# A change to a kernel

A Trainium2 kernel in raw Bass. Each change is traced through the code before it is run; then its result is given, and at the end why.

## The inputs

From the reference program:

~~~python
D_MODEL = 1024
BATCH = 1
SEQ = 1024
DEPTH = 1
PLE_DIM = 256
D_POOL = D_MODEL // 2
POOL_WINDOWS = (2, 4, 8, 16)
N_POOL_GROUPS = len(POOL_WINDOWS)
POOL_GROUP_DIM = D_POOL // N_POOL_GROUPS
SB_HEADS = 8
SB_HEAD_DIM = 64
D_SB = SB_HEADS * SB_HEAD_DIM
Q_BLOCK = 128
D_FF = ((8 * D_MODEL // 3 + 255) // 256) * 256
D_IN = D_POOL + 3 * D_SB + 2 * D_MODEL
RMS_EPS = 1e-6
ML_H = 4
ML_HD = D_MODEL // 8
ML_W = ML_H * ML_HD
ML_CONV = 4
ML_CHUNK = 64
ATT_H = 8
ATT_KV = 2
ATT_HD = 64
ATT_W = ATT_H * ATT_HD
WINDOW = 128
ATT_BLOCK = WINDOW
ROPE_THETA = 10000.0
MIX_W = ML_W + ATT_W
IN_COLS = 4 * ML_W + 2 * ML_H + ATT_W + 2 * ATT_KV * ATT_HD
D_FF_2 = 2816
FFN_CONV = 3
N_MOD = 6
_drawn_inputs = setup_inputs
def setup_inputs(seed=0):
    out = dict(first_inputs(seed))
    for name, value in second_inputs(seed + 1).items():
        if name != "x":
            out[name + "_2"] = value
    return out
def setup_inputs(seed=0):
    import zlib
    import numpy as np
    out = dict(_drawn_inputs(seed))
    spreads = {}
    factors = {'norm_mix': 4.479,
     'pool_scale': 6.354,
     'norm_ffn': 4.471,
     'norm_ple': 200.0,
     'norm_final': 2.759,
     'pre_mix_g_2': 3.991,
     'ml_conv_b_2': 64.0,
     'ml_i_b_2': 200.0,
     'ml_norm_g_2': 24.983,
     'attn_sinks_2': 51.912,
     'attn_norm_g_2': 15.416,
     'post_mix_g_2': 10.343,
     'pre_ffn_g_2': 2.919,
     'ffn_conv_b_2': 7.697,
     'post_ffn_g_2': 11.192}
    for name, (base, spread) in spreads.items():
        noise = np.random.default_rng([zlib.crc32(name.encode()), seed]).standard_normal(out[name].shape)
        drawn = base * np.exp(spread * noise) if base else spread * noise
        out[name] = __import__('jax').numpy.asarray(drawn.astype(out[name].dtype))
    for name, factor in factors.items():
        out[name] = (out[name] * factor).astype(out[name].dtype)
    return out
~~~

## The kernel

This version passes the check below. Parts that the changes do not touch are left out, as marked.

~~~python
from contextlib import ExitStack
import numpy as np
import concourse.bass as bass
from concourse import mybir
F32 = mybir.dt.float32
F32R = mybir.dt.float32r
BF16 = mybir.dt.bfloat16
ACT = mybir.ActivationFunctionType
ALU = mybir.AluOpType
AX = mybir.AxisListType
P = 128
T = 1024
D = 1024
KD = D // P
NB = T // P
HALF = 512
NH = T // HALF
EPS = 1e-6
# ... lines 19 to 26 left out
AT_H, AT_KV, AT_DIM = 8, 2, 64
# ... lines 28 to 33 left out
    at = 0
# ... lines 35 to 49 left out
def constants():
# ... lines 51 to 55 left out
    put("ones", np.ones((P, P), np.float32))
    k2 = np.arange(2 * P)[None, :]
    masks = np.where(j >= p, NEG, 0.0).astype(np.float32)
    half = AT_DIM // 2
# ... lines 60 to 70 left out
    inv = (np.float32(10000.0) ** (-np.arange(half, dtype=np.float32) / np.float32(half))).astype(np.float32)
    ang = (np.arange(T, dtype=np.float32)[None, :] * inv[:, None]).astype(np.float32).astype(np.float64)
# ... lines 73 to 75 left out
SHARED = {name: place for place, names in {
    "sigmoids": ("fail", "beta"),
    "weights": ("weight_hi", "y_part"),
# ... lines 79 to 85 stand in the diff
    "mixed_hi": ("ya_hi", "pl_hi"),
    "ffn_hi": ("p_hi", "hid_hi", "ffn_in"),
    "ml_act": ("ml_inv", "num_sq", "inter_out", "k_tok", "d"),
# ... lines 89 to 91 left out
    "modulation": ("ada", "mod", "gain"),
    "gating_v": ("gate", "gate_scaled", "up", "pg", "pg_emb", "g_a", "g_b"),
    "ml_small": ("ml_ss_scaled", "ml_scale", "ml_den"),
    "at_small": ("o_den", "row_max", "at_max", "sink", "neg_max", "prob_t", "o_tok", "o_normed", "o_out"),
    "u_steps": ("u_sum", "u_mean", "u_zero", "u", "u_centred", "pooled"),
    "branches": ("by_a", "by_b", "merged"),
    "rotated": ("rot_sin", "q_at", "k_both"),
    "tap": ("conv_zero", "ffn_zero", "conv", "ffn_conv", "ffn_prod", "early_gated", "h_early"),
    "normed_sum": ("y_normed", "x_final", "y_add"),
    "normed_sum_g": ("y_normed_g", "x_mid_g", "x_out_g"),
}.items() for name in names}
class Signals:
    def __init__(self, nc, stack, known):
        self.nc, self.stack, self.known = nc, stack, known
        self.sems, self.value = {}, {}
        self.at = {}
# ... lines 108 to 113 left out
    def of(self, name, key, by=1):
        place, sem = self.sem(name)
        self.value[place] += by
        assert (name, key) not in self.at, (name, key)
        self.at[name, key] = self.value[place]
        return sem, by
class Await:
    def __init__(self, signals, engine):
        self.signals, self.engine, self.past = signals, engine, {}
    def wait_ge(self, name, key):
        place, sem = self.signals.sem(name)
        known = self.signals.known
        value = known[name, key] if known else 1
        if self.past.get(place, 0) < value:
            self.past[place] = value
            self.engine.wait_ge(sem, value)
    def own(self, name):
        place, sem = self.signals.sem(name)
        value = self.signals.value[place]
        if self.past.get(place, 0) < value:
            self.past[place] = value
            self.engine.wait_ge(sem, value)
class Pairs:
    def __init__(self, mem):
        self.mem, self.n, self.place, self.emptied = mem, 0, {}, [()] * 4
    def take(self, use, emptied):
        i = self.n % 4
        self.n += 1
        self.place[use] = i
        before, self.emptied[i] = self.emptied[i], emptied
        return before
    def begin(self, n, emptied):
        self.n, self.emptied = n, list(emptied)
    def whole(self, use):
        i = self.place[use]
        return self.mem[:, 2 * i:2 * i + 2, :].rearrange("p a b -> p (a b)")
    def half(self, use, n):
        return self.mem[:, 2 * self.place[use] + n, :]
# ... lines 152 to 155 left out
        for part in range(3):
# ... lines 157 to 197 left out
        for g, par, before in ((1, 0, False), (1, 0, True), (1, 1, False), (1, 1, True), (0, 0, False), (0, 1, False)):
# ... lines 199 to 201 left out
CHUNKS = mixing_chunks()
# ... lines 203 to 206 left out
    return max(i for i, (j, par, g, before, _, first, _) in enumerate(CHUNKS) if fits(j, par, g, first // 4))
def quad_where(fits):
    return max(q for q, (j, par, g, _) in enumerate(QUADS) if fits(j, par, g))
# ... lines 210 to 212 left out
def two_blocks(nc, io, known=None):
    with ExitStack() as ctx:
        S = Signals(nc, ctx, known)
# ... lines 216 to 224 left out
        mod = sb("mod", [P, 6 * KD])
        gain = sb("gain", [P, 4 * KD])
        w_raw = sb("w_raw", [P, 2, 1024])
        w_hi = sb("w_hi", [P, 2, 1024], F32R)
        w_lo = sb("w_lo", [P, 2, 1024], F32R)
        tmp = sb("tmp_mem", [P, 2, T])
        norm_row = sb("norm_row", [P, T])
        h_hi = sb("h_hi", [P, KD, T], F32R)
        h_lo = sb("h_lo", [P, KD, T], F32R)
        eps_col = sb("eps_col", [P, 2])
        psum = ctx.enter_context(nc.psum_tensor("psum_mem", [P, 8, HALF], F32))
        pairs = Pairs(psum)
        first = ExitStack()
# ... lines 238 to 305 left out
        at = ExitStack()
# ... lines 307 to 334 left out
        BESIDE = (GATES,) + tuple(range(16))
        def steps_beside(at_step):
            return 3 if at_step < NB else 2
# ... lines 338 to 345 stand in the diff
        with ExitStack() as xs:
            next_row = sb_in(xs, "next_row", [P, T])
            x_mid = sb_in(xs, "x_mid", [P, KD, T])
            plain_back = sb_in(xs, "plain_row_back", [P, T])
        with ExitStack() as ff:
            ffn_in = [sb_in(ff, f"ffn_conv_in{i}", [P, FP + T]) for i in range(2)]
# ... lines 352 to 362 left out
        def const(name, n=P, rows=P):
            return consts[0:rows, CONST[name]:CONST[name] + n]
        def vec(name, i=0, n=1):
            return vecs[:, VEC[name] + i:VEC[name] + i + n]
        def half_of(n):
            return slice(n * HALF, (n + 1) * HALF)
        def head_rows(par):
            return slice(64 * par, 64 * par + 64)
        def block_of(b):
            return slice(b * P, (b + 1) * P)
# ... lines 373 to 376 left out
        unit_end = {}
# ... lines 378 to 383 left out
        def tensor(e):
            w = Await(S, e)
            taken = [0]
            def take(name):
                n = taken[0]
                assert units[n][0] == name, (n, units[n][0], name)
                taken[0] = n + 1
                return n
            def h_rhs(stage, ks=range(KD), low=lambda k: "h_lo"):
                return [(h_hi[:, k, :], h_lo[:, k, :], (("h_hi", (stage, k)), (low(k), (stage, k)))) for k in ks]
            def keep_clock(out, n):
                for _ in range(n):
                    e.matmul(out[:, 0:P], const("ones"), const("ident"), start=True, stop=True, skip_group_check=True)
            def project(use, n, rhs, emptied, blocks=range(KD), beside=0):
# ... lines 398 to 401 left out
                for at, b in enumerate(blocks):
                    high, low = w_hi[:, i, block_of(b)], w_lo[:, i, block_of(b)]
                    x_high, x_low, events = rhs[at]
                    for event in events:
                        w.wait_ge(*event)
                    for part, (wt, x) in enumerate(((high, x_high), (high, x_low), (low, x_high))):
                        w.wait_ge("w_lo" if part == 2 else "w_hi", n)
                        for half in range(NH):
                            made = e.matmul(pairs.half(use, half), wt, x[:, half_of(half)],
                                            start=at == 0 and part == 0, stop=at == len(rhs) - 1 and part == 2,
                                            skip_group_check=True)
# ... lines 413 to 416 left out
            def one(name, use, rhs, emptied, blocks=range(KD)):
                for _ in project(use, take(name), rhs, emptied, blocks):
                    pass
            def two(names, uses, rhs, emptied, beside=0):
                steps = [project(use, take(name), rhs, until, beside=beside if use is uses[0] else 0)
                         for name, use, until in zip(names, uses, emptied)]
                for _ in range(KD - TAIL):
                    for s in steps:
                        next(s)
                for s in steps:
                    for _ in s:
                        pass
            def sum_partitions(stage, row, emptied, event=None, beside=0):
                use = ("sum", stage)
                for before in pairs.take(use, emptied):
                    w.wait_ge(*before)
                keep_clock(pairs.half(use, 0), beside)
                if event:
                    w.wait_ge(*event)
                for half in range(NH):
                    e.matmul(pairs.half(use, half), const("ones"), row[:, half_of(half)], start=True, stop=True,
                             skip_group_check=True).then_inc(*S.of("sum", (stage, half)))
# ... lines 439 to 456 left out
            def qkv_steps(j):
                for part in range(3):
                    n = take("w_qkv")
                    i = n % 2
                    for half in range(NH):
# ... lines 462 to 467 left out
                        for k in range(KD):
                            high, low = w_hi[:, i, block_of(k)], w_lo[:, i, block_of(k)]
# ... lines 470 to 472 left out
                            made = e.matmul(out, low, h_hi[:, k, cols], start=False, stop=k == KD - 1,
                                            skip_group_check=True)
# ... lines 475 to 482 left out
            def score(i):
                j, par, g, before, n, first, blocks = CHUNKS[i]
# ... lines 485 to 703 left out
            def attend_mix(n, g, filler):
# ... lines 705 to 707 left out
                for hp in range(HG // 2):
# ... lines 709 to 725 left out
                    for hh in range(2):
                        h = g * HG + 2 * hp + hh
                        for kb in kbs:
                            vb = (k0 // P + kb) * P + g * AT_DIM
                            made = e.matmul(bank(4)[:, h * AT_DIM:(h + 1) * AT_DIM],
                                            prob_t[hp][:, hh * 2 * P + kb * P:hh * 2 * P + (kb + 1) * P],
                                            v_at[:, vb:vb + AT_DIM], start=kb == 0, stop=kb == kbs[-1],
                                            skip_group_check=True)
# ... lines 734 to 748 left out
            steps = [(n, g) for n in range(NB) for g in range(AT_KV)]
# ... lines 750 to 829 left out
            def chunk_out(c):
# ... lines 831 to 835 left out
                for h in range(ML_H):
                    made = turn(bank(5)[:, block_of(h)], h_norm[c % 2][:, h, :])
                made.then_inc(*S.of("h_turned", c))
            order = (4, 5, 6, 7, 0, 1, 2, 3)
            rhs_out = [(h_hi[:, k, :], h_lo[:, k, :],
                        (("h_hi", ("ml", 7)), ("h_lo_g", ("ml", 7))) if k < 4 else
                        (("h_hi", ("back", k - 4)), ("h_lo", ("back", k - 4)))) for k in order]
# ... lines 843 to 853 left out
            rows_out = [project(("out2", m), take("w_out2"), rhs_out, (("y_scaled", m),), order) for m in range(2)]
            for _ in range(4):
                next(rows_out[0])
            chunk_out(NB - 1)
            for _ in range(4):
                next(rows_out[1])
# ... lines 860 to 892 stand in the diff
                cols = half_of(half)
                if half == 1:
                    w.wait_ge("inv_m", ("ffn2", 0))
                    keep_clock(bank(SUM_BANK), CLOCK_END)
                w.wait_ge("row_g", ("ffn2", 6, half))
                e.matmul(bank(SUM_BANK), const("ones"), norm_row[:, cols], start=True, stop=False, skip_group_check=True)
                w.wait_ge("square", ("ffn2", 7, half))
                e.matmul(bank(SUM_BANK), const("ones"), tmp[:, 0, cols], start=False, stop=True,
                         skip_group_check=True).then_inc(*S.of("sum", ("ffn2", half)))
            for i in range(4):
                for event in pairs.take(("end", i), ()):
                    w.wait_ge(*event)
            rhs_end = hidden("b", N_GROUPS - 1, hid_hi_b, hid_lo_b)
            ends = [take("w_down2") for _ in range(2)]
            for half in range(NH):
                for m in range(KD):
                    n, at = ends[m // 4], half * KD + m
                    i = n % 2
                    if at >= END_BANKS:
                        w.wait_ge("y_add", (N_GROUPS - 1, (at - END_BANKS) % KD, (at - END_BANKS) // KD))
                    for k, (x_high, x_low, events) in enumerate(rhs_end):
                        b = (m % 4) * FFN_GROUP + k
                        for event in events:
                            w.wait_ge(*event)
                        high, low = w_hi[:, i, block_of(b)], w_lo[:, i, block_of(b)]
                        for part, (wt, x) in enumerate(((high, x_high), (high, x_low), (low, x_high))):
                            w.wait_ge("w_lo" if part == 2 else "w_hi", n)
                            made = e.matmul(end_bank(half, m), wt, x[:, half_of(half)], start=k == 0 and part == 0,
                                            stop=k == FFN_GROUP - 1 and part == 2, skip_group_check=True)
# ... lines 922 to 927 left out
        def added(stage, k):
            return ("row_v" if k >= KD - 2 or stage == "a" else "row_g"), (stage, k)
        def scalar(e):
# ... lines 931 to 941 left out
            def unit():
                taken[0] += 1
                ahead(1)
            def logarithms():
                e.preload_act_table_set("natural_log_exp_and_others")
            def square(stage, k, out, in_, scale=1.0):
                e.activation(out, in_, ACT.Square, bias=0.0, scale=scale).then_inc(*S.of("square", (stage, k)))
            def inverse(stage, row, t, sums=None, eps=0):
                logarithms()
                for half in range(NH):
                    cols = half_of(half)
                    r = row[:, cols]
                    w.wait_ge("sum", (stage, half) if sums is None else (stage, sums, half))
                    e.activation(r, pairs.half(("sum", stage), half), ACT.Ln, bias=eps_col[:, eps:eps + 1],
                                 scale=1.0 / D).then_inc(*S.of("inv", (stage, half, "ln")))
                    w.own("inv")
                    e.activation(r, r, ACT.Exp, bias=0.0, scale=-0.5).then_inc(*S.of("inv", (stage, half, "exp")))
                    w.own("inv")
                    e.activation(t[:, cols], r, ACT.Square, bias=0.0,
                                 scale=(0.5 / D) ** 0.5).then_inc(*S.of("inv", (stage, half, "square")))
# ... lines 962 to 1016 left out
            for i in range(len(CHUNKS) + MIX_AFTER + 5):
# ... lines 1018 to 1035 left out
                if 0 <= i - 2 < len(CHUNKS):
                    t = i - 2
                    n, blocks, q = CHUNKS[t][4], CHUNKS[t][6], t // 4
# ... lines 1039 to 1313 left out
            steps = [(n, g) for n in range(NB) for g in range(AT_KV)]
# ... lines 1315 to 1394 left out
            for c in range(NB):
# ... lines 1396 to 1409 left out
                if c == EARLY:
                    for _ in filler:
                        pass
                    ahead(2)
                    attention_back(0)
                if c in OPENED:
# ... lines 1416 to 1420 left out
                    logarithms()
# ... lines 1422 to 1431 left out
            chunk_out(NB - 1)
            w.wait_ge("state", (7, 3))
            w.wait_ge("h_lo_g", ("ml", 7))
# ... lines 1435 to 1478 stand in the diff
                    for i in range(g * FFN_GROUP, (g + 1) * FFN_GROUP):
# ... lines 1480 to 1486 stand in the diff
                            if n == 0:
                                s = tmp[:, i % 2, :]
                                w.wait_ge("ffn_conv", (i, 0))
# ... lines 1490 to 1493 left out
                        e.copy(hid_hi_b[g % 2][:, i % FFN_GROUP, :], tmp[:, i % 2, :]).then_inc(
                            *S.of("hid_hi", ("b", i)))
                if g > 0:
                    for half in range(2):
                        unit()
# ... lines 1499 to 1505 stand in the diff
                w.wait_ge("y_add", (N_GROUPS - 1, m, half))
                if half == 0 and m in (1, 2):
                    w.wait_ge("hid_lo", ("b", KF - 3 + m))
                elif m >= 3:
                    w.wait_ge("row_g", ("ffn2", m - 2, half))
                e.activation(norm_row[:, cols] if m == 0 else tmp[:, (m - 1) % 2, cols], y[:, m, cols], ACT.Square,
                             bias=0.0, scale=1.0).then_inc(*S.of("square", ("ffn2", m, half)))
            def end_inverse(half):
                r = norm_row[:, half_of(half)]
                w.wait_ge("sum", ("ffn2", half))
                e.activation(r, bank(SUM_BANK), ACT.Ln, bias=eps_col[:, 0:1],
                             scale=1.0 / D).then_inc(*S.of("inv", ("ffn2", half, "ln")))
                w.own("inv")
                e.activation(r, r, ACT.Exp, bias=0.0, scale=-0.5).then_inc(*S.of("inv", ("ffn2", half, "exp")))
                w.own("inv")
                e.activation(tmp[:, 1, half_of(half)], r, ACT.Square, bias=0.0,
                             scale=(0.5 / D) ** 0.5).then_inc(*S.of("inv", ("ffn2", half, "square")))
            def end_norm(half):
                w.wait_ge("inv_v", ("ffn2", half))
                w.wait_ge("y_add", (N_GROUPS - 1, KD - 1, half))
                e.copy(bank(NORM_BANKS[half]), norm_row[:, half_of(half)]).then_inc(*S.of("end_norm", half))
            def end_gain(half, m):
                w.own("square")
                e.activation(y[:, m, half_of(half)], y[:, m, half_of(half)], ACT.Copy, bias=0.0,
                             scale=gain[:, 3 * KD + m:3 * KD + m + 1]).then_inc(*S.of("y_scaled2", (m, half)))
            logarithms()
# ... lines 1532 to 1547 left out
        def vector(e):
            w = Await(S, e)
            def inverse(stage, row, t, eps=EPS):
                for half in range(NH):
                    cols, v = half_of(half), pairs.half(("sum", stage), half)
                    w.wait_ge("inv", (stage, half, "square"))
                    e.scalar_tensor_tensor(out=t[:, cols], in0=v, scalar=D * eps, in1=t[:, cols], op0=ALU.add,
                                           op1=ALU.mult).then_inc(*S.of("inv_m", (stage, half)))
                    w.own("inv_m")
                    e.scalar_tensor_tensor(out=row[:, cols], in0=t[:, cols], scalar=1.5, in1=row[:, cols],
                                           op0=ALU.subtract, op1=ALU.mult,
                                           reverse0=True).then_inc(*S.of("inv_v", (stage, half)))
            def add_square(stage, k, row, t):
                w.wait_ge("square", (stage, k))
                if stage != "a":
                    w.wait_ge(*added(stage, k - 1))
                elif k == 1:
                    w.wait_ge("square", (stage, 0))
                else:
                    w.own("row_v")
                e.tensor_tensor(row, row, t, ALU.add).then_inc(*S.of("row_v", (stage, k)))
# ... lines 1569 to 1823 left out
                e.tensor_tensor(mod[:, cols], pairs.whole(("mod", part))[:, 0:KD], vec("b_ada", part * KD, KD),
                                ALU.add).then_inc(*S.of("mod", part))
# ... lines 1826 to 1912 left out
            def normed_to_h(stage, x, row, gains, shifts):
                def low(k):
                    w.wait_ge("h_hi", (stage, k))
                    e.scalar_tensor_tensor(out=h_lo[:, k, :], in0=tmp[:, k % 2, :], scalar=shifts(k),
                                           in1=h_hi[:, k, :].bitcast(F32), op0=ALU.add,
                                           op1=ALU.subtract).then_inc(*S.of("h_lo", (stage, k)))
                w.own("inv_v")
                for k in range(KD):
                    if k >= 2:
                        w.own("h_lo")
                    e.scalar_tensor_tensor(out=tmp[:, k % 2, :], in0=x[:, k, :], scalar=gains(k), in1=row[:, :],
                                           op0=ALU.mult, op1=ALU.mult).then_inc(*S.of("normed", (stage, k)))
                    if k > 0:
                        low(k - 1)
                low(KD - 1)
# ... lines 1928 to 2095 left out
            steps = [(n, g) for n in range(NB) for g in range(AT_KV)]
# ... lines 2097 to 2202 left out
            def attention_back(j):
                w.wait_ge("h_hi", ("back", j))
                e.tensor_tensor(h_lo[:, 4 + j, :], tmp[:, j % 2, :], h_hi[:, 4 + j, :].bitcast(F32),
                                ALU.subtract).then_inc(*S.of("h_lo", ("back", j)))
# ... lines 2207 to 2231 left out
            w.wait_ge("h_hi", ("ml", 7))
            w.wait_ge("h_lo_g", ("ml", 7))
            for m in range(KD):
# ... lines 2235 to 2263 stand in the diff
                e.memset(ffn_in[n][:, 0:FP], 0.0).then_inc(*S.of("ffn_zero", n))
            w.own("ffn_zero")
            for g in range(N_GROUPS + 1):
                if g < N_GROUPS:
                    for i in range(g * FFN_GROUP, (g + 1) * FFN_GROUP):
                        s = tmp[:, i % 2, :]
                        for n, (c, dst) in enumerate(((i, s), (KF + i, ffn_value[:, :]))):
                            w.wait_ge("ffn_in", (i, n))
                            if n == 0:
                                if i >= 2:
# ... lines 2274 to 2280 stand in the diff
                                 vec("ffn_conv_b", c), "ffn_conv", (i, n))
                        w.wait_ge("gelu", i)
                        w.own("ffn_conv")
# ... lines 2284 to 2287 left out
                        e.tensor_tensor(hid_lo_b[g % 2][:, i % FFN_GROUP, :], s,
                                        hid_hi_b[g % 2][:, i % FFN_GROUP, :].bitcast(F32),
                                        ALU.subtract).then_inc(*S.of("hid_lo", ("b", i)))
                if 1 < g < N_GROUPS:
                    for m in range(KD):
                        w.wait_ge("full", ("w_down2", g - 1, m))
                        w.wait_ge("y_first", (0, m))
                        w.own("y_add")
                        e.tensor_tensor(y[:, m, :], y[:, m, :], pairs.whole(("w_down2", g - 1, m)),
                                        ALU.add).then_inc(*S.of("y_add", (g - 1, m)))
            def end_add(half, m):
                cols = half_of(half)
                w.wait_ge("full", ("w_down2", N_GROUPS - 1, m, half))
                w.own("y_add")
                e.tensor_tensor(y[:, m, cols], y[:, m, cols], end_bank(half, m),
                                ALU.add).then_inc(*S.of("y_add", (N_GROUPS - 1, m, half)))
            def end_inverse(half):
                t, r = tmp[:, 1, half_of(half)], norm_row[:, half_of(half)]
                w.wait_ge("inv", ("ffn2", half, "square"))
                e.scalar_tensor_tensor(out=t, in0=bank(SUM_BANK), scalar=D * EPS, in1=t, op0=ALU.add,
                                       op1=ALU.mult).then_inc(*S.of("inv_m", ("ffn2", half)))
                w.own("inv_m")
                e.scalar_tensor_tensor(out=r, in0=t, scalar=1.5, in1=r, op0=ALU.subtract, op1=ALU.mult,
                                       reverse0=True).then_inc(*S.of("inv_v", ("ffn2", half)))
# ... lines 2312 to 2336 left out
        def gpsimd(e):
# ... lines 2338 to 2349 left out
            def unit():
                taken[0] += 1
                ahead(1)
            def add_square(stage, k, row, t):
                w.wait_ge("square", (stage, k))
                w.wait_ge(*(("square", (stage, 0)) if k == 1 else added(stage, k - 1)))
                e.tensor_tensor(row, row, t, ALU.add).then_inc(*S.of("row_g", (stage, k)))
# ... lines 2357 to 2499 left out
            def chunk_out(c):
                w.wait_ge("h_hi", ("ml", c))
                e.tensor_tensor(h_lo[:, 0:ML_H, block_of(c)], h_norm[c % 2][:, :, :],
                                h_hi[:, 0:ML_H, block_of(c)].bitcast(F32),
                                ALU.subtract).then_inc(*S.of("h_lo_g", ("ml", c)))
            def early_out(h):
                w.wait_ge("h_hi", ("early", h))
                e.tensor_tensor(h_lo[:, h, 0:EARLY * P], q_ml[h][:, 0:EARLY * P],
                                h_hi[:, h, 0:EARLY * P].bitcast(F32),
                                ALU.subtract).then_inc(*S.of("h_lo_g", ("early", h)))
            chunk_scores(0)
            for c in range(NB):
# ... lines 2512 to 2520 left out
                    chunk_out(c - 1)
                if c == EARLY + 1:
                    for h in range(ML_H):
# ... lines 2524 to 2547 stand in the diff
                if g < N_GROUPS:
                    for i in range(g * FFN_GROUP, (g + 1) * FFN_GROUP):
                        if i > 0:
# ... lines 2551 to 2555 left out
            for half in range(NH):
                cols = half_of(half)
                for m in range(1, KD - 1):
                    w.wait_ge("square", ("ffn2", m, half))
                    if m > 1:
                        w.own("row_g")
                    else:
                        w.wait_ge("square", ("ffn2", 0, half))
                    e.tensor_tensor(norm_row[:, cols], norm_row[:, cols], tmp[:, (m - 1) % 2, cols],
                                    ALU.add).then_inc(*S.of("row_g", ("ffn2", m, half)))
            for half in range(NH):
                cols = half_of(half)
                w.wait_ge("inv_v", ("ffn2", half))
                for k in END_POOL[half]:
                    w.wait_ge("y_scaled2", (k, half))
                    e.tensor_tensor(y[:, k, cols], y[:, k, cols], norm_row[:, cols],
                                    ALU.mult).then_inc(*S.of("y_normed_g", ("x_out_g", k, half)))
                    w.wait_ge(f"in_x{k}", "last")
                    w.own("y_normed_g")
                    e.tensor_tensor(x_last[:, k, cols], x_last[:, k, cols], y[:, k, cols],
                                    ALU.add).then_inc(*S.of("x_out_g", (k, half)))
        def sync(e):
# ... lines 2578 to 2587 left out
            def unit(n=1):
                taken[0] += n
                ahead(1)
# ... lines 2591 to 2737 left out
            def attention_back(j):
                if j >= 2:
                    w.wait_ge("h_hi", ("back", j - 2))
                    w.wait_ge("h_lo", ("back", j - 2))
# ... lines 2742 to 2759 left out
            w.wait_ge("h_lo", ("back", 3))
            e.dma_start(plain_back[:, :], io["row_park"]).then_inc(*S.of("in_row", 0, 16))
            for m in range(KD):
                unit()
                for k in range(2 * m, min(2 * m + 2, KD)):
                    e.dma_start(x_mid[:, k, :], io["x_park"][k]).then_inc(*S.of(f"in_x{k}", "mid", 16))
# ... lines 2766 to 2772 stand in the diff
                    for i in range(g * FFN_GROUP, (g + 1) * FFN_GROUP):
                        if i > 0:
                            unit()
# ... lines 2776 to 2779 left out
            for k in range(KD):
                w.wait_ge(f"parked{k}", "mid")
            w.wait_ge("full", ("w_down2", N_GROUPS - 2, KD - 1))
            w.wait_ge("hid_lo", ("b", KF - 1 - FFN_GROUP))
            for k in range(KD):
                e.dma_start(x_last[:, k, :], io["x_park"][k]).then_inc(*S.of(f"in_x{k}", "last", 16))
            for half in range(NH):
                for k in range(KD):
                    w.wait_ge("x_out_g" if k in END_POOL[half] else "x_out", (k, half))
                    e.dma_start(io["out"][k][:, half_of(half)],
                                x_last[:, k, half_of(half)]).then_inc(*S.of("out", (k, half), 16))
# ... lines 2791 to 2798 left out
def stripes(w, first=0, last=None, k=KD, m=1):
    w = w[:, first:last]
# ... lines 2801 to 2833 left out
    for name, key in (("norm_mix", "norm_mix"), ("norm_ffn", "norm_ffn"), ("norm_ple", "norm_ple"),
                      ("norm_final", "norm_final"), ("pool_scale", "pool_scale"), ("pre_mix_g", "pre_mix_g_2"),
                      ("ml_conv_w", "ml_conv_w_2"), ("ml_conv_b", "ml_conv_b_2"), ("ml_norm_g", "ml_norm_g_2"),
                      ("attn_norm_g", "attn_norm_g_2"), ("post_mix_g", "post_mix_g_2"),
                      ("pre_ffn_g", "pre_ffn_g_2"), ("ffn_conv_w", "ffn_conv_w_2"), ("ffn_conv_b", "ffn_conv_b_2"),
                      ("post_ffn_g", "post_ffn_g_2"), ("b_ada", "b_ada_2"), ("c", "c_2")):
# ... lines 2840 to 2865 left out
~~~

## The check

Each version is built for the chip and then run in the instruction-level simulator with its race detector on. The run must end, and the outputs must be finite and agree with the reference within bounds. A version can fail by a data race, a semaphore race, a deadlock, NaN or inf, wrong values, a read of memory that it has not written, or a refusal by the build. The simulator fills memory that was never written with NaN and refuses most reads of bytes that still belong to an earlier tile.

## Change 1, to the kernel above

~~~diff
--- before.py
+++ after.py
@@ -79,7 +79,7 @@
     "weight_lows": ("weight_lo", "y"),
     "yb_low": ("yb_lo",),
     "rope_in": ("v_at", "v_at_raw"),
-    "y_scaled": ("y_first", "y_scaled2", "end_norm"),
+    "y_scaled": ("y_first", "norm_copy", "y_scaled2", "end_norm"),
     "gate_sig": ("c_silu", "emb", "pg_sig", "silu", "g_sig", "gelu"),
     "vg_out": ("vg_raw",),
     "prob": ("prob_t_a", "sink_exp", "o_scale"),
@@ -338,8 +338,11 @@
         STEPS_FIRST, STEPS_BETWEEN, STEPS_CHUNK = 4, 8, 4
         OPENED = (2, 2, 4, 5)
         GATED_FROM = OPENED
-        CLOCK_VALUES, CLOCK_NORM, CLOCK_CHUNK, CLOCK_SQUARE, CLOCK_END = 5, 38, (11, 18, 24), 15, 11
+        CLOCK_VALUES, CLOCK_NORM, CLOCK_CHUNK, CLOCK_END = 5, 38, (11, 18, 24), 11
         EARLY = 5
+        MID_POOL = (2, 5, 7)
+        def summed(k):
+            return "x_mid_g" if k in MID_POOL else "x_mid"
         FP = FFN_CONV - 1
         ys = ExitStack()
         y = sb_in(ys, "y_mem", [P, KD, T])
@@ -860,33 +863,92 @@
             for row in rows_out:
                 for _ in row:
                     pass
-            for m in range(2, KD):
+            for m in range(2, 6):
                 one("w_out2", ("out2", m), rhs_out, (("y_scaled", m),), order)
                 if m == 2:
                     w.wait_ge("in_row", 0)
                     sum_partitions("plain", plain_back, (("inv_m", ("plain", 1)),))
-            use = ("sum", "mid")
-            for event in pairs.take(use, (("inv_m", ("mid", 1)),)):
+            def halved(use, n, half, rhs, blocks=range(KD)):
+                i, cols = n % 2, half_of(half)
+                for at, b in enumerate(blocks):
+                    high, low = w_hi[:, i, block_of(b)], w_lo[:, i, block_of(b)]
+                    x_high, x_low, events = rhs(at, half)
+                    for event in events:
+                        w.wait_ge(*event)
+                    for part, (wt, x) in enumerate(((high, x_high), (high, x_low), (low, x_high))):
+                        w.wait_ge("w_lo" if part == 2 else "w_hi", n)
+                        made = e.matmul(pairs.half(use, half), wt, x[:, cols], start=at == 0 and part == 0,
+                                        stop=at == KD - 1 and part == 2, skip_group_check=True)
+                    if at == KD - 1:
+                        made.then_inc(*S.of("full", use + (half,)))
+                    yield
+                unit_end[n] = ("full", use + (half,))
+            def add_up(use, half, row, first, last):
+                made = e.matmul(pairs.half(use, half), const("ones"), row[:, half_of(half)], start=first, stop=last,
+                                skip_group_check=True)
+                if last:
+                    made.then_inc(*S.of("sum", (use[1], half)))
+            ends = [take("w_out2") for _ in range(2)]
+            sum_out, sum_mid = ("sum", "out2"), ("sum", "mid")
+            for m in (6, 7):
+                for event in pairs.take(("out2", m), (("y_scaled", (7, 1)), ("x_mid", (6, 1)))):
+                    w.wait_ge(*event)
+            for event in pairs.take(sum_mid, (("normed", ("ffn2", 7, 1)),)):
                 w.wait_ge(*event)
-            sum_partitions("out2", norm_row, (("inv_m", ("out2", 1)),), ("row_v", ("out2", 7)))
-            keep_clock(pairs.half(use, 0), CLOCK_NORM)
-            w.wait_ge("y_scaled", 7)
-            for k in range(KD):
-                if k == 1:
-                    keep_clock(pairs.half(("out2", 7), 0), CLOCK_SQUARE)
-                w.wait_ge("square", ("mid", k))
-                for half in range(NH):
-                    e.matmul(pairs.half(use, half), const("ones"), tmp[:, (k + 1) % 2, half_of(half)], start=k == 0,
-                             stop=k == KD - 1, skip_group_check=True).then_inc(*S.of("sum", ("mid", k, half)))
+            for event in pairs.take(sum_out, (("x_mid", (6, 1)),)):
+                w.wait_ge(*event)
+            def rhs_half(at, half):
+                return rhs_out[at]
+            for m in (6, 7):
+                for _ in halved(("out2", m), ends[m - 6], 0, rhs_half, order):
+                    pass
+            row = halved(("out2", 6), ends[0], 1, rhs_half, order)
+            for at in range(KD):
+                next(row)
+                if at == 2:
+                    w.wait_ge("row_g", ("out2", 5))
+                    add_up(sum_out, 0, norm_row, True, False)
+                    w.wait_ge("square", ("out2", 6, 0))
+                    add_up(sum_out, 0, tmp[:, 0, :], False, False)
+                elif at == 3:
+                    w.wait_ge("square", ("out2", 7, 0))
+                    add_up(sum_out, 0, tmp[:, 1, :], False, True)
+            for _ in row:
+                pass
+            for _ in halved(("out2", 7), ends[1], 1, rhs_half, order):
+                pass
+            add_up(sum_out, 1, norm_row, True, False)
+            w.wait_ge("square", ("out2", 6, 1))
+            add_up(sum_out, 1, tmp[:, 0, :], False, False)
+            w.wait_ge("square", ("out2", 7, 1))
+            add_up(sum_out, 1, tmp[:, 1, :], False, True)
+            for half in range(NH):
+                for k in range(KD):
+                    w.wait_ge("square", ("mid", k, half))
+                    add_up(sum_mid, half, y[:, k, :], k == 0, k == KD - 1)
+            h_ffn2 = [(h_hi[:, k, :], h_lo[:, k, :],
+                       (("h_hi", ("ffn2", k, 1)), ("h_lo", ("ffn2", k, 1)))) for k in range(KD)]
             for g in range(N_GROUPS + 1):
                 if g < N_GROUPS:
                     for i in range(g * FFN_GROUP, (g + 1) * FFN_GROUP):
                         if i == 0:
-                            two(("w_gate2", "w_up2"), (("gate2", 0), ("up2", 0)), h_rhs("ffn2"),
-                                ((("ffn_in", (0, 0)),), (("ffn_in", (0, 1)),)), CLOCK_NORM)
+                            firsts = [(("gate2", 0), take("w_gate2")), (("up2", 0), take("w_up2"))]
+                            for n, (use, _) in enumerate(firsts):
+                                for event in pairs.take(use, (("ffn_in", (0, n)),)):
+                                    w.wait_ge(*event)
+                            for half in range(NH):
+                                steps = [halved(use, n, half, lambda k, half: (
+                                    h_hi[:, k, :], h_lo[:, k, :],
+                                    (("h_hi", ("ffn2", k, half)), ("h_lo", ("ffn2", k, half))))) for use, n in firsts]
+                                for _ in range(KD):
+                                    for s in steps:
+                                        next(s)
+                                for s in steps:
+                                    for _ in s:
+                                        pass
                         else:
-                            one("w_gate2", ("gate2", i), h_rhs("ffn2"), (("ffn_in", (i, 0)),))
-                            one("w_up2", ("up2", i), h_rhs("ffn2"), (("ffn_in", (i, 1)),))
+                            one("w_gate2", ("gate2", i), h_ffn2, (("ffn_in", (i, 0)),))
+                            one("w_up2", ("up2", i), h_ffn2, (("ffn_in", (i, 1)),))
                 if 0 < g < N_GROUPS:
                     down(g - 1, "w_down2", hidden("b", g - 1, hid_hi_b, hid_lo_b), "y_first" if g == 1 else "y_add")
             def end_sum(half):
@@ -1435,44 +1497,84 @@
             w.wait_ge("h_lo", ("back", 3))
             w.wait_ge("intra", (7, 1))
             w.wait_ge("h_turned", 7)
-            for m in range(KD):
-                unit()
-                out = pairs.whole(("out2", m))
-                w.wait_ge("full", ("out2", m))
+            def out_row(m, half=None):
+                whole = half is None
+                cols = slice(0, T) if whole else half_of(half)
+                out = pairs.whole(("out2", m)) if whole else pairs.half(("out2", m), half)
+                key = m if whole else (m, half)
+                w.wait_ge("full", ("out2", m) if whole else ("out2", m, half))
                 if m >= 3:
-                    w.wait_ge(*added("out2", m - 2))
+                    w.wait_ge(*added("out2", min(m - 2, 5)))
                 if m == 4:
                     w.wait_ge("inv_v", ("plain", 1))
-                square("out2", m, norm_row[:, :] if m == 0 else tmp[:, m % 2, :], out)
-                e.activation(y[:, m, :], out, ACT.Copy, bias=0.0,
-                             scale=gain[:, KD + m:KD + m + 1]).then_inc(*S.of("y_scaled", m))
+                e.activation(norm_row[:, cols] if m == 0 else tmp[:, m % 2, cols], out, ACT.Square, bias=0.0,
+                             scale=1.0).then_inc(*S.of("square", ("out2", m) if whole else ("out2", m, half)))
+                e.activation(y[:, m, cols], out, ACT.Copy, bias=0.0,
+                             scale=gain[:, KD + m:KD + m + 1]).then_inc(*S.of("y_scaled", key))
+            for m in range(6):
+                unit()
+                out_row(m)
                 if m == 2:
                     w.wait_ge(*added("out2", 2))
                     inverse("plain", plain_back, tmp[:, 0, :])
-            w.wait_ge("row_v", ("out2", 6))
-            inverse("out2", norm_row, tmp[:, 0, :])
-            for k in range(KD):
-                w.wait_ge("x_mid_g" if k % 3 == 2 else "x_mid", k)
-                if k == 0:
-                    w.wait_ge("row_v", ("out2", 7))
-                elif k == 1:
-                    w.wait_ge("inv_v", ("out2", 1))
-                else:
-                    w.wait_ge("sum", ("mid", k - 2, 1))
-                square("mid", k, tmp[:, (k + 1) % 2, :], x_mid[:, k, :])
+            def inverse_half(stage, half, row, t):
+                cols = half_of(half)
+                r = row[:, cols]
+                w.wait_ge("sum", (stage, half))
+                e.activation(r, pairs.half(("sum", stage), half), ACT.Ln, bias=eps_col[:, 0:1],
+                             scale=1.0 / D).then_inc(*S.of("inv", (stage, half, "ln")))
+                w.own("inv")
+                e.activation(r, r, ACT.Exp, bias=0.0, scale=-0.5).then_inc(*S.of("inv", (stage, half, "exp")))
+                w.own("inv")
+                e.activation(t[:, cols], r, ACT.Square, bias=0.0,
+                             scale=(0.5 / D) ** 0.5).then_inc(*S.of("inv", (stage, half, "square")))
+            def norm_to_sbuf(half):
+                w.wait_ge("inv_v", ("out2", half))
+                e.copy(norm_row[:, half_of(half)], pairs.half(("sum", "out2"), half)).then_inc(*S.of("norm_copy", half))
+            def mid_square(k, half):
+                w.wait_ge(summed(k), (k, half))
+                e.activation(y[:, k, half_of(half)], x_mid[:, k, half_of(half)], ACT.Square, bias=0.0,
+                             scale=1.0).then_inc(*S.of("square", ("mid", k, half)))
+            def h_row(k, half):
+                cols = half_of(half)
+                w.wait_ge("normed", ("ffn2", k, half))
+                w.wait_ge("full", ("out2", KD - 1, 1))
+                e.activation(h_hi[:, k, cols], tmp[:, k % 2, cols], ACT.Identity,
+                             bias=mod[:, 3 * KD + k:3 * KD + k + 1], scale=1.0).then_inc(*S.of("h_hi", ("ffn2", k, half)))
+            unit()
+            logarithms()
+            out_row(6, 0)
+            out_row(7, 0)
+            inverse_half("out2", 0, norm_row, tmp[:, 0, :])
+            out_row(6, 1)
+            norm_to_sbuf(0)
+            unit()
+            mid_square(0, 0)
+            mid_square(1, 0)
+            out_row(7, 1)
+            mid_square(2, 0)
+            inverse_half("out2", 1, norm_row, tmp[:, 0, :])
+            mid_square(3, 0)
+            mid_square(4, 0)
+            norm_to_sbuf(1)
             ahead(2)
-            w.wait_ge("sum", ("mid", 6, 1))
-            inverse("mid", next_row, tmp[:, 1, :], sums=7)
-            for k in range(KD):
-                w.wait_ge("normed", ("ffn2", k))
-                w.wait_ge("full", ("out2", KD - 1))
-                e.activation(h_hi[:, k, :], tmp[:, k % 2, :], ACT.Identity, bias=mod[:, 3 * KD + k:3 * KD + k + 1],
-                             scale=1.0).then_inc(*S.of("h_hi", ("ffn2", k)))
+            for k in (6, 5, 7):
+                mid_square(k, 0)
+            mid_square(0, 1)
+            mid_square(1, 1)
+            inverse_half("mid", 0, next_row, tmp[:, 1, :])
+            for k in (3, 2, 4, 6, 5, 7):
+                mid_square(k, 1)
+            for half in range(NH):
+                for k in range(KD):
+                    h_row(k, half)
+                    if half == 0 and k == 3:
+                        inverse_half("mid", 1, next_row, tmp[:, 1, :])
             taken[0] += 2
             ahead(1)
             for k in range(KD):
                 w.wait_ge(f"parked{k}", "mid")
-            w.wait_ge("h_lo", ("ffn2", KD - 1))
+            w.wait_ge("h_lo", ("ffn2", KD - 1, 1))
             w.wait_ge("ffn_zero", 1)
             for g in range(N_GROUPS + 1):
                 if g < N_GROUPS:
@@ -1480,7 +1582,7 @@
                         for n, name in enumerate(("gate2", "up2")):
                             if i > 0:
                                 unit()
-                            w.wait_ge("full", (name, i))
+                            w.wait_ge("full", (name, i) if i > 0 else (name, 0, 1))
                             if i > 0:
                                 w.wait_ge("ffn_conv", (i - 1, n))
                             e.copy(ffn_in[n][:, FP:], pairs.whole((name, i))).then_inc(*S.of("ffn_in", (i, n)))
@@ -1499,7 +1601,7 @@
                         for m in range(4 * half, 4 * half + 4):
                             if g == 1:
                                 w.wait_ge("full", ("w_down2", 0, m))
-                                w.wait_ge("x_mid_g" if m % 3 == 2 else "x_mid", m)
+                                w.wait_ge("sum", ("mid", 1))
                                 e.copy(y[:, m, :], pairs.whole(("w_down2", 0, m))).then_inc(*S.of("y_first", (0, m)))
             def end_square(half, m):
                 cols = half_of(half)
@@ -2235,29 +2337,54 @@
                 if m == 0:
                     inverse("plain", plain_back, tmp[:, 0, :])
                     w.own("inv_v")
-                if m >= 6:
-                    add_square("out2", m, norm_row[:, :], tmp[:, m % 2, :])
                 w.wait_ge(f"in_x{m}", "mid")
                 e.scalar_tensor_tensor(out=x_mid[:, m, :], in0=x_mid[:, m, :], scalar=vec("norm_final", m),
                                        in1=plain_back[:, :], op0=ALU.mult, op1=ALU.mult).then_inc(*S.of("x_final", m))
-            def normed_sum(x, y_name, x_name):
+            def inverse_half(stage, half, row, t):
+                cols, v = half_of(half), pairs.half(("sum", stage), half)
+                w.wait_ge("inv", (stage, half, "square"))
+                e.scalar_tensor_tensor(out=t[:, cols], in0=v, scalar=D * EPS, in1=t[:, cols], op0=ALU.add,
+                                       op1=ALU.mult).then_inc(*S.of("inv_m", (stage, half)))
+                w.own("inv_m")
+                e.scalar_tensor_tensor(out=v, in0=t[:, cols], scalar=1.5, in1=row[:, cols], op0=ALU.subtract,
+                                       op1=ALU.mult, reverse0=True).then_inc(*S.of("inv_v", (stage, half)))
                 w.own("inv_v")
+            def normed_sum(half):
+                cols, norm = half_of(half), pairs.half(("sum", "out2"), half)
+                w.wait_ge("y_scaled", (7, half))
                 w.own("x_final")
+                for i, k in enumerate(k for k in range(KD) if k not in MID_POOL):
+                    t = pairs.half(("out2", 6 + i % 2), half)
+                    e.tensor_tensor(t, y[:, k, cols], norm, ALU.mult).then_inc(*S.of("y_normed", (k, half)))
+                    w.own("y_normed")
+                    e.tensor_tensor(x_mid[:, k, cols], x_mid[:, k, cols], t, ALU.add).then_inc(*S.of("x_mid", (k, half)))
+            def normed_to_ffn(half):
+                cols, norm = half_of(half), pairs.half(("sum", "mid"), half)
+                def low(k):
+                    w.wait_ge("h_hi", ("ffn2", k, half))
+                    e.scalar_tensor_tensor(out=h_lo[:, k, cols], in0=tmp[:, k % 2, cols],
+                                           scalar=mod[:, 3 * KD + k:3 * KD + k + 1],
+                                           in1=h_hi[:, k, cols].bitcast(F32), op0=ALU.add,
+                                           op1=ALU.subtract).then_inc(*S.of("h_lo", ("ffn2", k, half)))
+                w.own("x_mid")
+                w.wait_ge("x_mid_g", (MID_POOL[-1], half))
                 for k in range(KD):
-                    if k % 3 != 2:
-                        w.wait_ge(y_name, k)
-                        e.tensor_tensor(y[:, k, :], y[:, k, :], norm_row[:, :],
-                                        ALU.mult).then_inc(*S.of("y_normed", (x_name, k)))
-                        w.own("y_normed")
-                        e.tensor_tensor(x[:, k, :], x[:, k, :], y[:, k, :], ALU.add).then_inc(*S.of(x_name, k))
-            inverse("out2", norm_row, tmp[:, 0, :])
-            normed_sum(x_mid, "y_scaled", "x_mid")
-            inverse("mid", next_row, tmp[:, 1, :])
-            w.wait_ge("x_mid_g", 5)
-            w.own("x_mid")
-            w.wait_ge("sum", ("mid", 7, 1))
-            normed_to_h("ffn2", x_mid, next_row, lambda k: gain[:, 2 * KD + k:2 * KD + k + 1],
-                        lambda k: mod[:, 3 * KD + k:3 * KD + k + 1])
+                    if k >= 2:
+                        w.own("h_lo")
+                    e.scalar_tensor_tensor(out=tmp[:, k % 2, cols], in0=x_mid[:, k, cols],
+                                           scalar=gain[:, 2 * KD + k:2 * KD + k + 1], in1=norm, op0=ALU.mult,
+                                           op1=ALU.mult).then_inc(*S.of("normed", ("ffn2", k, half)))
+                    if k > 0:
+                        low(k - 1)
+                low(KD - 1)
+            inverse_half("out2", 0, norm_row, tmp[:, 0, :])
+            normed_sum(0)
+            inverse_half("out2", 1, norm_row, tmp[:, 0, :])
+            normed_sum(1)
+            inverse_half("mid", 0, next_row, tmp[:, 1, :])
+            normed_to_ffn(0)
+            inverse_half("mid", 1, next_row, tmp[:, 1, :])
+            normed_to_ffn(1)
             for k in range(KD):
                 w.wait_ge(f"parked{k}", "mid")
             for n in range(2):
@@ -2274,7 +2401,7 @@
                                     w.wait_ge("hid_hi", ("b", i - 2))
                                     w.wait_ge("hid_lo", ("b", i - 2))
                                 else:
-                                    w.wait_ge("h_hi", ("ffn2", KD - 1))
+                                    w.wait_ge("h_hi", ("ffn2", KD - 1, 1))
                             else:
                                 w.own("ffn_prod")
                             taps(ffn_in[n], dst, FFN_CONV, lambda q: vec("ffn_conv_w", 2 * KF * q + c),
@@ -2524,24 +2651,26 @@
                         early_out(h)
             chunk_out(NB - 1)
             w.wait_ge("state", (7, 3))
-            for m in range(KD):
+            for m in range(6):
                 unit()
-                if 0 < m < 6:
+                if 0 < m:
                     add_square("out2", m, norm_row[:, :], tmp[:, m % 2, :])
-            def normed_sum(stage, x, y_name, x_name):
-                w.wait_ge("inv_v", (stage, 1))
-                for k in range(2, KD, 3):
-                    w.wait_ge(y_name, k)
-                    e.tensor_tensor(y[:, k, :], y[:, k, :], norm_row[:, :],
-                                    ALU.mult).then_inc(*S.of("y_normed_g", (x_name, k)))
-                    if x_name == "x_mid_g":
-                        w.wait_ge("x_final", k)
-                    else:
-                        w.wait_ge(f"in_x{k}", "last")
+            def normed_sum(half):
+                cols = half_of(half)
+                w.wait_ge("norm_copy", half)
+                w.wait_ge("y_scaled", (7, half))
+                for k in MID_POOL:
+                    e.tensor_tensor(y[:, k, cols], y[:, k, cols], norm_row[:, cols],
+                                    ALU.mult).then_inc(*S.of("y_normed_g", (k, half)))
+                    w.wait_ge("x_final", k)
                     w.own("y_normed_g")
-                    e.tensor_tensor(x[:, k, :], x[:, k, :], y[:, k, :], ALU.add).then_inc(*S.of(x_name, k))
-            normed_sum("out2", x_mid, "y_scaled", "x_mid_g")
+                    e.tensor_tensor(x_mid[:, k, cols], x_mid[:, k, cols], y[:, k, cols],
+                                    ALU.add).then_inc(*S.of("x_mid_g", (k, half)))
+            unit()
+            normed_sum(0)
+            unit()
             ahead(2)
+            normed_sum(1)
             taken[0] += 2
             ahead(1)
             for g in range(N_GROUPS + 1):
@@ -2766,7 +2895,7 @@
             ahead(2)
             unit(2)
             for k in range(KD):
-                w.wait_ge("x_mid_g" if k % 3 == 2 else "x_mid", k)
+                w.wait_ge(summed(k), (k, 1))
                 e.dma_start(io["x_park"][k], x_mid[:, k, :]).then_inc(*S.of(f"parked{k}", "mid", 16))
             for g in range(N_GROUPS + 1):
                 if g < N_GROUPS:
~~~

### Trace

1. Hunks in order.
- SHARED: `norm_copy` joins the scalar semaphore place "y_scaled".
- Constants: `CLOCK_SQUARE` goes; `MID_POOL = (2, 5, 7)` and `summed` come in.
- tensor: out2 rows 6 and 7 run per half; four new pair takes; `add_up` sums into `sum_out` and `sum_mid`; first gate2/up2 run per half.
- scalar: `out_row`, `inverse_half`, `norm_to_sbuf`, `mid_square` (writes `y`), `h_row` per half; keys gain a half index; `y_first` waits on `sum (mid,1)`.
- vector: `inverse_half` writes the inverse into PSUM; `normed_sum` uses the out2 6/7 banks as scratch; `normed_to_ffn` uses `tmp`.
- gpsimd: `add_square` for m 1..5; `normed_sum` per half.
- sync: the park waits on `summed(k), (k,1)`.

2. Pair slots. Call the slot of out2 2 s. The takes give plain s+1, out2 3 s+2, out2 4 s+3, out2 5 s, out2 6 s+1, out2 7 s+2, `sum_mid` s+3, `sum_out` s, gate2 0 s+1, up2 0 s+2, gate2 1 s+3, up2 1 s. The count of takes equals the old code's. Each half is its own bank. out2 6 waits `inv_m (plain,1)`, out2 7 `y_scaled 3`, `sum_mid` `y_scaled 4`, `sum_out` `y_scaled 5`. gate2 0 and up2 0 wait `x_mid (6,1)`, vector's last use of the scratch banks (k runs 0,1,3,4,6). gate2 1 waits `normed (ffn2,7,1)`, the last read of `sum_mid`. The scalar copy in `norm_to_sbuf(1)` reads `sum_out` and is not in up2 1's list, but `h_hi (ffn2,k,1)` comes later on scalar and gates those matmuls.

3. PSUM flags and operands. `add_up` sets `start` on the first matmul of each bank, and the interleaved groups sit in different banks. Vector's `tensor_tensor(t, y, norm)` has one PSUM input and an fp32 PSUM output. `inverse_half` has either `in0=v` or `out=v`, so one PSUM input at most. These are legal.

4. Does `norm_to_sbuf` collide with vector on the `sum_out` bank? Scalar runs `w.wait_ge("inv_v", ("out2", half))` and then `e.copy(norm_row[...], pairs.half(("sum","out2"), half))`. Vector passes `w.own("inv_v")`, waits `y_scaled (7, half)` and reads `norm`, the same bank, in `tensor_tensor(t, y, norm)`. For half 0, `y_scaled (7,0)` fires in `out_row(7,0)`, before `norm_to_sbuf(0)`. Vector has no wait on `norm_copy`, and scalar has none on `y_normed`. Both engines are released by the same `inv_v` and read one bank on all 128 partitions. The Trainium skill, PSUM — Partial Sum Buffer, states that any two engines on one bank and quadrant raise `PSUM_COLLISION`, ScalarE read with VectorE read included. This is an unordered bank conflict, in both halves.

5. `tmp[:, 0]` in out2. Scalar's `inverse_half("out2",0)` writes `norm_row` and `tmp[:,0]` in cols 0 after `sum (out2,0)`, the last matmul reading them. The Trainium skill, TensorE: Matmul & The Clock Gate, says matmuls complete in program order, so the earlier `add_up` reads are finished. `out_row(6,1)` writes `tmp[:,0]` half 1 after `row_g (out2,4)`. The plain inverse's vector use of `tmp[:,0]` was covered by `inv_v (plain,1)` at m == 4. `out_row(7,·)` waits `row_g (out2,5)`, the reader of `tmp[:,1]`. These close.

6. `norm_row` rewrite. Vector reads `row[:, cols]` in the `inv_v` instruction, and the scalar copy waits on `inv_v`. Gpsimd reads after `norm_copy`, and `y_scaled (7,half)` covers rows 0..7 on the one scalar semaphore. Ordered.

7. `mid_square` overwrites `y[:,k,half]` after `summed(k)`. For vector rows, `x_mid (k,half)` follows `own("y_normed")`, the read of `y`. For pool rows, `x_mid_g` is itself the last read. Tensor waits `square (mid,k,half)`. Scalar issues 6,5,7 and 3,2,4 out of order, but semaphore values are cumulative, so the waits hold.

8. `tmp[:, 1]` in the mid stage. Scalar order: `h_row(0..3, 0)`, then `inverse_half("mid",1,next_row,tmp[:,1,:])`, which writes cols half 1. Half 0 work uses cols half 0 only. The earlier reader of `tmp[:,1]` half 1 is `add_up(sum_out,1,...)`, before `sum (mid,1)` on tensor. In `normed_to_ffn(half)`, k=1 writes `tmp[:,1,cols]` after `own("inv_v")`, and k=0 writes `tmp[:,0,cols]`, last read by the `inv_v (out2,half)` instruction, which was waited on. For k≥2, `own("h_lo")` at k waits for low(k-2), which followed `h_hi (k-2)`. `next_row` is written by Ln before it is read. On the `sum_mid` bank, scalar's Ln read precedes `inv square`, which vector waits for. No second reader overlaps there.

9. Deadlock walk. Scalar `out_row(6,0)` needs `full (out2,6,0)`, which needs weights `ends[0]`; `out_row(7,0)` needs `ends[1]` while only one `unit()` has run in this stretch. Previously seven `unit()` calls preceded row 6 and eight preceded row 7; `unit` calls `ahead(1)`, so seven calls plausibly prepare the weights of row 7 one ahead. Gpsimd also reaches seven `unit()` calls before `normed_sum(0)`. The body of `ahead` is left out. The next `unit()` on scalar comes after `norm_to_sbuf(0)` and could wait on `unit_end` of row 6, set to `full (out2,6,1)`, which scalar has already passed. Gpsimd's eighth `unit()` follows `normed_sum(0)`, whose inputs do not need it. `ahead(2)` could wait on `full (out2,7,1)`, which tensor reaches without scalar's later work.

10. Rest of the chain. `sum (out2,1)` needs `square (out2,7,1)`, issued after `mid_square(1,0)`, which needs `x_mid (1,0)` from vector's `normed_sum(0)`, available. `sum (mid,0)` needs all half 0 squares, issued before `inverse_half("mid",0)`. `mid_square(0,1)` needs `normed_sum(1)`, which needs `inv (out2,1)`, issued earlier. Tensor takes gate2 0 only after `sum (mid,1)`. Vector's `normed_to_ffn(0)` needs `h_row(k,0)`, which follows `mid_square(7,1)` and so gpsimd's `normed_sum(1)`, gated by `norm_copy 1`. No cycle appears in the printed lines.

11. Scratch banks. Vector writes the out2 6/7 half banks after `y_scaled (7,half)`, scalar's last read of them. At i=2 it rewrites the bank of out2 6, read by the add at i=0; `own("y_normed")` of i=1 lies between them on the same FIFO engine, and that instruction was issued after the add. Tensor meanwhile writes the half 1 banks, which are different banks.

12. Remaining waits. `h_row` overwrites `h_hi` after `full (out2,7,1)`, the last out2 matmul, and `low` follows `h_hi`. `y_first` waits `sum (mid,1)`, after tensor's reads of `y`. The park waits `(k,1)`, cumulative over half 0. The removed `row_v` adds for rows 6 and 7 are replaced by direct `add_up` terms, so the sum still holds eight squares.

13. Weighing. Values, keys and the wait graph hold as far as printed. The one open fault is step 4: scalar's copy and vector's multiplies read the `sum_out` bank with no semaphore between them, on every schedule, first in half 0. The forecast is a failure by PSUM bank conflict; the doubt lies in whether the race detector counts a read against a read.

Verdict before the run: it fails with a data race (chance of passing: 30 in 100).

### Result

The version failed with a data race.

~~~text
PsumBankConflict: PSUM bank conflict (core 0): DVE READ(psum_mem) and the earlier Activation READ(psum_mem) both use PSUM bank 2, partitions 0-31, and nothing orders them: the earlier instruction is Activation instruction #1108 and engine DVE is only synchronized with Activation instructions through #1105.
Prior Instruction I-16260 : ACT TensorCopy wait:S[s_inv_v]>=11 out=[dt.float32@norm_row_set:[[1024, 128], [1, 512]]] in=[dt.float32@psum_mem_set+1024:[[4096, 128], [1, 512]]]  update:S[s_y_scaled]++1
Current Instruction I-19393 : DVE TensorTensor wait:S[s_normed_sum]>=8 out=[dt.float32@psum_mem_set+2048:[[4096, 128], [1, 512]]] in=[dt.float32@y_mem_set:[[8192, 128], [1, 512]], dt.float32@psum_mem_set+1024:[[4096, 128], [1, 512]]] op=AluOpType.mult  update:S[s_normed_sum]++1
~~~

## Trying a fix

Step 4 found this fault: I-16260 is the copy in `norm_to_sbuf(0)`, I-19393 the first multiply of vector's `normed_sum(0)`, both reading bank 2. DVE is synchronized only through #1105, while the copy is #1108. Vector has to wait for `norm_copy` of the same half, which also mends half 1.

~~~diff
--- before.py
+++ after.py
@@ -2352,4 +2352,5 @@
             def normed_sum(half):
                 cols, norm = half_of(half), pairs.half(("sum", "out2"), half)
+                w.wait_ge("norm_copy", half)
                 w.wait_ge("y_scaled", (7, half))
                 w.own("x_final")
~~~

Scalar's copy already follows `inv_v`, and now vector's multiplies follow the copy, so the two reads of each bank are ordered. `norm_copy` 0 needs only `out_row(6, 1)` and earlier work; `norm_copy` 1 needs squares up to row 4 of half 0, fed by the finished `normed_sum(0)`. No cycle shows. The risk left is a second fault hidden behind this one, or in the left-out body of `ahead`. Chance of passing: 84 in 100.

The patched version passed the check.

The pass confirms that the added wait orders the two reads in both halves and closes no cycle in the simulator; the patched version was not run on a chip. It cures the fault. Vector's multiplies give up their overlap with `out_row(6, 1)` in half 0 and with `mid_square(3, 0)` and `mid_square(4, 0)` in half 1. "fed by the finished `normed_sum(0)`" is true of vector's rows 0, 1, 3 and 4 alone. Row 2 comes from gpsimd's own `normed_sum(0)`, which need not be finished by then; it waits for `norm_copy` 0 and for no later work of vector, so no cycle follows.

## Why change 1 failed

The rule comes from the Trainium skill, PSUM — Partial Sum Buffer: two engines on one bank and quadrant at once raise `PSUM_COLLISION`, reads included, and colliding readers mostly get wrong data, so a chip is harmed whenever the two overlap. In the earlier kernel the inverse went to `norm_row` in SBUF, and `inv square` ordered scalar's Ln read of the bank before vector's read.

The trace in hindsight. The forecast was right. Step 4 decided it, with the true pair and half 0. Step 2's slots fit the message: s = 1 gives `sum_out` bank 2 and out2 6 bank 4. The result settles step 13's doubt: read against read counts.

Step 11 holds. Step 9 guessed at the left-out `ahead`; the pass with the same `unit()` calls shows no deadlock in the simulator. Step 5 misnames `sum (out2,0)` as the last matmul reading `norm_row` and `tmp[:,0]`; that matmul reads `tmp[:, 1, :]`, and only the program order cited next in the step covers the two earlier readers. The trace named no second fault, and the run showed none.

To carry over. When a change parks a value in a PSUM bank for reuse, list every engine that touches that bank. For each two accesses by different engines to one 32-partition quadrant of it, find a chain of waits that orders them, two reads included. That both wait on the same producer does not order them against each other.
